# A change to a kernel

A Trainium2 kernel in Tile. Each change is traced through the code before it is run; then its result is given, and at the end why.

## The inputs

From the reference program:

~~~python
D_MODEL = 1024
BATCH = 1
SEQ = 512
DEPTH = 1
N_HEADS = 8
HEAD_DIM = 64
D_ATT = N_HEADS * HEAD_DIM
IDX_HEADS = 8
IDX_DIM = 32
TOPK_MAX = 256
Q_BLOCK = 128
D_RNN = 1024
RNN_BLOCKS = 16
RNN_BW = D_RNN // RNN_BLOCKS
CONV_W = 4
LRU_C = 8.0
D_FF = 2816
EPS = 1e-6
SPLITS = (D_ATT, HEAD_DIM, HEAD_DIM, IDX_HEADS * IDX_DIM, IDX_DIM, IDX_HEADS,
          D_RNN, D_RNN, D_MODEL, D_MODEL)
N_IN = sum(SPLITS)
kernel_name = "hybrid_dsa_rglru_macaron"
_drawn_inputs = setup_inputs
def setup_inputs(seed: int = 0) -> dict:
    key = jax.random.key(seed)
    ks = jax.random.split(key, 24)
    f32 = jnp.float32
    def w(k, shape, fan_in):
        return jax.random.normal(k, shape, f32) * (fan_in ** -0.5)
    def gain(k, shape):
        return 1.0 + 0.01 * jax.random.normal(k, shape, f32)
    u = jax.random.uniform(ks[13], (DEPTH, D_RNN), f32, minval=0.9, maxval=0.999)
    a0 = u ** (1.0 / LRU_C)
    lam = jnp.log(a0) - jnp.log1p(-a0)
    return {
        "x": jax.random.normal(ks[0], (BATCH, SEQ, D_MODEL), f32),
        "ffn1_norm": gain(ks[1], (DEPTH, D_MODEL)),
        "ffn1_wg": w(ks[2], (DEPTH, D_MODEL, D_FF), D_MODEL),
        "ffn1_wu": w(ks[3], (DEPTH, D_MODEL, D_FF), D_MODEL),
        "ffn1_wd": w(ks[4], (DEPTH, D_FF, D_MODEL), D_FF),
        "mix_norm": gain(ks[5], (DEPTH, D_MODEL)),
        "w_in": w(ks[6], (DEPTH, D_MODEL, N_IN), D_MODEL),
        "conv_w": w(ks[7], (DEPTH, CONV_W, D_RNN), CONV_W),
        "conv_b": 0.01 * jax.random.normal(ks[8], (DEPTH, D_RNN), f32),
        "rg_wa": w(ks[9], (DEPTH, RNN_BLOCKS, RNN_BW, RNN_BW), RNN_BW),
        "rg_ba": 0.01 * jax.random.normal(ks[10], (DEPTH, D_RNN), f32),
        "rg_wx": w(ks[11], (DEPTH, RNN_BLOCKS, RNN_BW, RNN_BW), RNN_BW),
        "rg_bx": 0.01 * jax.random.normal(ks[12], (DEPTH, D_RNN), f32),
        "rg_lam": lam,
        "w_att_proj": w(ks[14], (DEPTH, D_ATT, D_MODEL), D_ATT),
        "w_rnn_proj": w(ks[15], (DEPTH, D_RNN, D_MODEL), D_RNN),
        "w_out": w(ks[16], (DEPTH, D_MODEL, D_MODEL), D_MODEL),
        "ffn2_norm": gain(ks[17], (DEPTH, D_MODEL)),
        "ffn2_wg": w(ks[18], (DEPTH, D_MODEL, D_FF), D_MODEL),
        "ffn2_wu": w(ks[19], (DEPTH, D_MODEL, D_FF), D_MODEL),
        "ffn2_wd": w(ks[20], (DEPTH, D_FF, D_MODEL), D_FF),
        "final_norm": gain(ks[21], (D_MODEL,)),
    }
def setup_inputs(seed=0):
    import zlib
    import numpy as np
    out = dict(_drawn_inputs(seed))
    spreads = {}
    factors = {'ffn1_norm': 8.0,
     'mix_norm': 7.183,
     'conv_b': 12.101,
     'rg_ba': 64.0,
     'rg_bx': 64.0,
     'ffn2_norm': 55.463,
     'final_norm': 30.109}
    for name, (base, spread) in spreads.items():
        noise = np.random.default_rng([zlib.crc32(name.encode()), seed]).standard_normal(out[name].shape)
        drawn = base * np.exp(spread * noise) if base else spread * noise
        out[name] = __import__('jax').numpy.asarray(drawn.astype(out[name].dtype))
    for name, factor in factors.items():
        out[name] = (out[name] * factor).astype(out[name].dtype)
    return out
~~~

## The kernel

This version passes the check below. Parts that the changes do not touch are left out, as marked.

~~~python
from contextlib import ExitStack
import numpy as np
import concourse.bass as bass
import concourse.tile as tile
from concourse import mybir
from concourse._compat import with_exitstack
from concourse.masks import make_identity
F32 = mybir.dt.float32
F32R = mybir.dt.float32r
AF = mybir.ActivationFunctionType
ALU = mybir.AluOpType
P = 128
S = 512
D = 1024
KD = D // P
DFF = 2816
KF = DFF // P
NH = 8
HD = 64
TOPK = 128
QB = 128
NQ = S // QB
EPS = 1e-6
NEG = -3.0e38
TAKEN = -3.4e38
SPLIT = -3.2e38
ENGINES = {mybir.EngineType.PE, mybir.EngineType.DVE, mybir.EngineType.Activation, mybir.EngineType.Pool, mybir.EngineType.SP}
CHUNKS = ((0, 7), (7, 14), (14, 22))
EARLY, LATE, SLACK, HEADS = 0.3, 1.0, 1.5, 4
AHEAD = 3
SLACKI = 2.5
GROUP = 2
AS = 3
SLOTS = 60
RAWS = 3
QLAG = 10.0
WARM = 8
HS = S // 2
LEAD = 4
DIRECT = 4
ORDER = """
i0 i1 k0 v0 e0 q0 x0 x1 q1 x2 r1 x3 g0 q2 x4 g1 g2 q3 x5 g3 r2 x6
g4 r3 g5 x7 a0 r4 g6 a1 r5 g7 r6 a2 a3 a4 a5 r7 a6 a7 R0 R1 R2 R3
R4 R5 R6 A0 A1 A2 A3 A4 A5 A6 R7 A7 O0 O1 O2 O3 O4 O5 O6 O7
"""
V_G1, V_GM, V_G2, V_GF = 0, 8, 16, 24
V_CW, V_CB, V_BA, V_BX, V_LAM = 32, 64, 72, 80, 88
NV = 96
class Plan:
    HOP = {"PE": 0.2, "DVE": 0.12, "ACT": 0.12, "POOL": 0.15, "SP": 0.0, "DMA": 0.0}
    SAME = 0.08
    def __init__(self):
        self.clear()
    def clear(self):
        self.time = dict.fromkeys(("PE", "DVE", "ACT", "POOL", "SP", "DMA"), 0.0)
        self.ready, self.read, self.writer, self.table = {}, {}, {}, None
        self.live = {}
    def rewind(self):
        self.time = dict.fromkeys(self.time, 0.0)
        self.ready, self.read, self.writer = {}, {}, {}
    def seen(self, name, by):
        writer = self.writer.get(name)
        if writer is None:
            return -1.0
        return self.ready[name] + ((0.0 if by == "PE" else self.SAME) if writer == by else self.HOP[writer])
    def engine(self, which, engine):
        return Planned(self, which, engine)
    def add(self, which, cost, outs, ins):
        start = self.time[which]
        for i in ins:
            start = max(start, self.seen(i.name, which))
        for o in outs:
            start = max(start, self.ready.get(o.name, -1.0), self.read.get(o.name, -1.0))
        end = self.time[which] = start + cost
        for i in ins:
            self.read[i.name] = max(end, self.read.get(i.name, 0.0))
        for o in outs:
            self.ready[o.name], self.writer[o.name] = end, which
    def copy(self, out, src):
        size = int(np.prod(out.shape)) * 4
        self.add("SP", 0.65, (), (src,))
        if out.shape[0] == P:
            for n in (self.ready, self.read):
                self.time["SP"] = max(self.time["SP"], n.get(out.name, 0.0))
        self.time["DMA"] = max(self.time["DMA"], self.time["SP"]) + size / 3.4e5
        self.writer[out.name] = "DMA"
        self.ready[out.name] = self.read[src.name] = self.time["DMA"] + (3.0 if out.shape[0] == P else QLAG)
    def take(self, tag, tile):
        self.live.setdefault(tag, {})[tile.name] = False
        return tile
    def drop(self, *tiles):
        for held in self.live.values():
            for t in tiles:
                if t.name in held:
                    held[t.name] = True
    def free(self, tag, bufs):
        held, now = self.live.setdefault(tag, {}), self.time["PE"]
        for n in [n for n, dropped in held.items() if dropped and self.read.get(n, 0.0) + 0.2 < now]:
            del held[n]
        return bufs - len(held)
class Planned:
    TABLES = {"Exp": "exp", "Tanh": "exp", "Silu": "silu", "Sqrt": "sqrt", "Sigmoid": "sigmoid"}
    def __init__(self, plan, which, engine):
        self.plan, self.which, self.engine = plan, which, engine
    def cost(self, name, aps, args, summed):
        n = int(np.prod(aps[0].shape[1:]))
        if self.which == "PE":
            if name == "transpose":
                return 0.111
            n = int(np.prod(aps[2].shape[1:]))
            slow = 4 if aps[1].dtype == F32 or n < 256 else 1
            return max(n, 256 if slow == 1 else 128) * slow / 2400 + 0.0133
        if self.which == "ACT":
            table = self.TABLES.get(next((a.name for a in args if isinstance(a, AF)), None))
            held = self.plan.table
            same = not table or table == held or (table == "exp" and "Tanh" in str(args) and held in ("sigmoid", "silu"))
            self.plan.table = held if same else table
            load = 0.0 if same else 1.3
            half = 0.08 * (aps[0].shape[0] < P)
            columns = sum(a.shape[-1] == 1 for a in aps)
            return load + 0.1 + n / 1200 + half + 0.09 * (columns > 0) + 0.06 * (columns > 1) + 0.1 * summed
        if self.which == "DVE":
            fast = name in ("tensor_scalar", "tensor_copy") and all(bass.MemoryType.PSUM not in str(a.space) for a in aps)
            more = 0.06 * any(a.shape[-1] == 1 for a in aps[1:]) + 0.09 * (aps[0].shape[0] < P)
            if name == "max":
                return 0.115 + int(np.prod(aps[1].shape[1:])) / 960
            more += {"match_replace": 0.1, "tensor_tensor_reduce": 0.03, "tensor_tensor_scan": n / 960}.get(name, 0.0)
            return 0.07 + more + n / (1920 if fast else 960)
        return n * {"tensor_scalar": 1.05, "scalar_tensor_tensor": 1.6, "memset": 1.0}.get(name, 2.25) / 1e3
    def dma_start(self, out, src, **kw):
        self.plan.copy(out, src)
        return self.engine.dma_start(out, src, **kw)
    def __getattr__(self, name):
        call = getattr(self.engine, name)
        def emit(*args, **kw):
            given = list(args) + list(kw.values())
            aps = [a for a in given if hasattr(a, "space")]
            outs = aps[:1] + ([kw["accum_out"]] if "accum_out" in kw else [])
            if name == "tensor_tensor_reduce":
                outs.append(args[-1])
            self.plan.add(self.which, self.cost(name, aps, given, "accum_out" in kw), outs, aps[1:])
            return call(*args, **kw)
        return emit
@with_exitstack
def hybrid_kernel(ctx, tc, xt, vec, w1u, w1d, wm, wki, wrg, watt, wrnn, wout, w2u, w2d, out):
    nc = tc.nc
    plan = Plan()
    V, A = plan.engine("DVE", nc.vector), plan.engine("ACT", nc.scalar)
    G, T = plan.engine("POOL", nc.gpsimd), plan.engine("PE", nc.tensor)
    Q = plan.engine("SP", nc.sync)
    const = ctx.enter_context(tc.tile_pool(name="const", bufs=1))
    resid = ctx.enter_context(tc.tile_pool(name="resid", bufs=1))
    big = ctx.enter_context(tc.tile_pool(name="big", bufs=SLOTS))
    ptp = ctx.enter_context(tc.tile_pool(name="ptp", bufs=1))
    raw = ctx.enter_context(tc.tile_pool(name="raw", bufs=RAWS))
    wsp = ctx.enter_context(tc.tile_pool(name="wsp", bufs=3))
    tmp = ctx.enter_context(tc.tile_pool(name="tmp", bufs=4))
    patt = ctx.enter_context(tc.tile_pool(name="patt", bufs=3))
    small = ctx.enter_context(tc.tile_pool(name="small", bufs=4))
    psp = ctx.enter_context(tc.tile_pool(name="psp", bufs=4, space=bass.MemoryType.PSUM))
    f = lambda ap: ap.bitcast(F32)
    cnt = [0]
    moving = {}
    def nm(s):
        cnt[0] += 1
        return f"{s}_{cnt[0]}"
    def slot(dt=F32, name="s"):
        return plan.take("slot", big.tile([P, S], dt, tag="slot", name=nm(name)))
    def work(name="t", cols=S):
        return plan.take("tmp", tmp.tile([P, cols], F32, tag="tmp", name=nm(name)))
    def awork(name="a"):
        return patt.tile([P, S], F32, tag="att", name=nm(name))
    def psum(tag="mm"):
        return psp.tile([P, S], F32, tag=tag, name=nm(tag))
    def psaux():
        return psum("aux")
    vt = const.tile([P, NV], F32, name="vt")
    x = [resid.tile([P, S], F32, name=f"x{k}") for k in range(KD)]
    ident = const.tile([P, P], F32, name="ident")
    mean = const.tile([P, P], F32, name="mean")
    epst = const.tile([P, 1], F32, name="epst")
    acc = resid.tile([P, S], F32, name="acc")
    rstd = resid.tile([P, S], F32, name="rstd")
    def col(base, k):
        return vt[:, base + k:base + k + 1]
    WMAX = KD * P
    def wtiles(cols):
        r = raw.tile([P, WMAX], F32, tag="raw", name=nm("wr"))[:, :cols]
        h = wsp.tile([P, WMAX], F32R, tag="wh", name=nm("wh"))[:, :cols]
        l = wsp.tile([P, WMAX], F32R, tag="wl", name=nm("wl"))[:, :cols]
        return r, h, l
    def wsplit(r, h, l):
        A.activation(h, r, AF.Copy)
        V.tensor_sub(l, r, f(h))
    def wload(src, cols):
        r, h, l = wtiles(cols)
        Q.dma_start(r, src)
        wsplit(r, h, l)
        return h, l
    def mm3(ps, w, c, y, start, stop):
        h, l = w
        yh, yl = y
        T.matmul(ps, h[:, c], yh, start=start, stop=False)
        T.matmul(ps, h[:, c], yl, start=False, stop=False)
        T.matmul(ps, l[:, c], yh, start=False, stop=stop)
    def gemm(ps, w, ys, ks, first=True, last=True, m=P, since=0, upto=None):
        n = len(ks)
        for i, k in list(enumerate(ks))[since:upto]:
            mm3(ps, w, slice(i * m, (i + 1) * m), ys[k], first and i == 0, last and i == n - 1)
    def split(src, h, l):
        A.activation(h, src, AF.Copy)
        V.tensor_sub(l, src, f(h))
    def square(k, sq, E):
        if E is A:
            A.activation(sq, x[k], AF.Square)
        else:
            E.tensor_mul(sq, x[k], x[k])
    def norm_sum(k):
        if k == 0:
            square(k, acc, A)
        else:
            sq = work("sq")
            square(k, sq, A)
            V.tensor_add(acc, acc, sq)
            plan.drop(sq)
    def norm_tile(k, g, sums=True):
        if sums:
            norm_sum(k)
        yh, yl = slot(F32R, "yh"), slot(F32R, "yl")
        A.activation(yh, x[k], AF.Copy, scale=col(g, k))
        V.scalar_tensor_tensor(yl, x[k], col(g, k), f(yh), op0=ALU.mult, op1=ALU.subtract)
        return yh, yl
    def waits(which, *tiles, aux=0, att=0, slots=0, key=None, mm=0, tmps=0):
        return which, tiles, aux, att, slots, key, mm, tmps
    def norm_steps(*sums, blocks=range(NQ)):
        pc, n = psaux(), len(blocks)
        for i, a in enumerate(sums):
            if i:
                yield waits("PE", a)
            for j, b in enumerate(blocks):
                T.matmul(pc[:, j * QB:(j + 1) * QB], a[:, b * QB:(b + 1) * QB], mean, start=i + j == 0,
                         stop=i == len(sums) - 1 and j == n - 1)
        yield waits("ACT", pc)
        sd = small.tile([P, NQ], F32, tag="st", name=nm("sd"))[:, :n]
        A.activation(sd, pc.rearrange("p (b c) -> p b c", c=QB)[:, :n, 0], AF.Sqrt, bias=epst)
        yield waits("DVE", sd)
        rs = small.tile([P, NQ], F32, tag="m8", name=nm("rs"))[:, :n]
        V.reciprocal(rs, sd)
        yield waits("PE", rs)
        pb = psaux()[:, :n * QB]
        for j in range(n):
            T.transpose(pb[:, j * QB:(j + 1) * QB], rs[:, j:j + 1].to_broadcast([P, P]), ident)
        yield waits("ACT", pb)
        A.activation(rstd[:, blocks[0] * QB:(blocks[-1] + 1) * QB], pb, AF.Copy)
    def norm_rest(steps):
        for _ in steps:
            pass
    lo, hi = slice(0, HS), slice(HS, S)
    def moving_operands(g):
        moving.update((n, []) for n in ("n11", "b21", "t2", "t1", "r", "q", "n22"))
        held = []
        for k in ("pth", "ptl"):
            t = ptp.tile([P, NQ * S], F32R, tag=k, name=nm("cm"))
            held.extend(t[:, i * S:(i + 1) * S] for i in range(NQ))
        def rounded(name, src, sign=1.0):
            o = held.pop(0) if len(held) else slot(F32R, "cm")
            moving[name].append(o)
            A.activation(o[:, lo], src, AF.Copy, scale=sign)
            return o, src
        def moved(name, src, soon=False):
            o, _ = rounded(name, src)
            if soon:
                V.tensor_sub(o[:, hi], src, f(o[:, lo]))
                return
            A.activation(o[:, hi], src, AF.Copy, scale=-1.0)
            G.dma_start(o[:, hi], src, accum_op=ALU.add)
        def negated(o, src):
            V.scalar_tensor_tensor(o[:, hi], src, -1.0, f(o[:, lo]), op0=ALU.mult, op1=ALU.subtract)
        for j in range(KD // 2):
            a, b = slot(F32, "ca"), slot(F32, "cb")
            if j % 2 == 0:
                rs, qs = awork("cr"), slot(F32, "cq")
            r, q = (t[:, (lo, hi)[j % 2]] for t in (rs, qs))
            for o, k in ((a, j), (b, j + KD // 2)):
                V.scalar_tensor_tensor(o, x[k], col(g, k), rstd, op0=ALU.mult, op1=ALU.mult)
            n11 = rounded("n11", a[:, lo], -1.0)
            n22 = rounded("n22", b[:, hi], -1.0)
            V.tensor_sub(r, a[:, hi], b[:, hi])
            V.tensor_sub(a[:, hi], a[:, hi], a[:, lo])
            moved("b21", b[:, lo])
            yield
            negated(*n11)
            V.tensor_sub(a[:, lo], b[:, hi], a[:, hi])
            V.tensor_sub(q, b[:, lo], a[:, lo])
            moved("t1", a[:, hi], j == KD // 2 - 1)
            moved("t2", a[:, lo], j == KD // 2 - 1)
            yield
            negated(*n22)
# ... lines 299 to 301 left out
    def ffn_act(pg, pu):
        tg, tu = work("tg"), slot(F32, "h")
        V.tensor_mul(tg, pg, rstd)
        A.activation(tg, tg, AF.Silu)
        V.tensor_mul(tu, pu, rstd)
        V.tensor_mul(tu, tu, tg)
        return tu
    def ffn_up(y, wu, n0, hs, g, waiting=(), given=()):
        H = KD // 2 * P
        f0 = n0 + DIRECT
        count = KF - f0
        ws = []
        direct = [(n, j) for n in range(n0, f0) for j in range(2)]
        raws, split_, sums, gates = list(given), [], [], []
        def fetch():
            if len(raws) < len(direct):
                r = raw.tile([P, WMAX], F32, tag="raw", name=nm("wr"))
                Q.dma_start(r, wu[direct[len(raws)]])
                raws.append(r)
        def prepare_direct():
            r = raws[len(split_)]
            h, l = (wsp.tile([P, WMAX], F32R, tag=t, name=nm(t)) for t in ("wh", "wl"))
            split_.append((h, l))
            A.activation(h, r, AF.Copy)
            yield
            V.tensor_sub(l, r, f(h))
        def results_direct(d):
            n, j = direct[d]
            if j == 0:
                gates.append(work("tg"))
                V.tensor_mul(gates[-1], sums[d], rstd)
                A.activation(gates[-1], gates[-1], AF.Silu)
                yield
            else:
                h = slot(F32, "h")
                V.tensor_mul(h, sums[d], rstd)
                yield
                V.tensor_mul(h, h, gates.pop())
                hs.append(h)
        def together(*steps):
            steps = list(steps)
            while steps:
                for i in list(steps):
                    try:
                        next(i)
                    except StopIteration:
                        steps.remove(i)
        class W:
            pass
        def load(w):
# ... lines 352 to 354 left out
            o.x = raw.tile([P, WMAX], F32, tag="raw", name=nm("wr"))
# ... lines 356 to 372 left out
        def prepare(i):
            p, w = stream[i]
            o = ws[w]
            if i % 2 == 0:
                units.append([wsp.tile([P, WMAX], F32R, tag=t, name=nm(t)) for t in ("wh", "wl")])
# ... lines 378 to 384 left out
            wsplit({1: lambda: o.x[:, :H], 2: lambda: o.x[:, H:], 6: lambda: o.s2, 5: lambda: o.s1, 7: lambda: o.s3,
                    4: lambda: o.a22, 3: lambda: o.s4}[p](), h, l)
        def products(i):
            p, w = stream[i]
            o = ws[w]
            if p == 1:
                o.beta = psum("mm")
            elif p == 2:
                o.p2 = psum("aux")
            elif p == 5:
                o.gamma = psum("aux")
            acc_ = {2: lambda: o.p2, 5: lambda: o.gamma, 3: lambda: o.gamma}.get(p, lambda: o.beta)()[:, lo]
            h, l = (t[:, i % 2 * H:(i % 2 + 1) * H] for t in units[i // 2])
            starts, opens = p in (1, 2, 5), dict(skip_group_check=p not in (1, 2, 5))
            for j in range(KD // 2):
                c = slice(j * P, (j + 1) * P)
                m = moving[{1: "n11", 2: "b21", 6: "t2", 5: "t1", 7: "r", 4: "q", 3: "n22"}[p]][j]
                T.matmul(acc_, h[:, c], m[:, lo], start=starts and j == 0, stop=False, **opens)
                T.matmul(acc_, h[:, c], m[:, hi], start=False, stop=False, **opens)
                T.matmul(acc_, l[:, c], m[:, lo], start=False, stop=j == KD // 2 - 1, **opens)
        def results(i):
            p, w = stream[i]
            o = ws[w]
# ... lines 408 to 435 left out
        with tc.manual_schedule(engines=ENGINES):
# ... lines 437 to 440 left out
            for d, (n, j) in enumerate(direct):
                sums.append(psum(("aux", "mm")[n % 2]))
                if d == 1:
                    norm_rest(norm)
                    hs.extend(ffn_act(*p) for p in waiting)
                gemm(sums[d], split_[d], y, range(KD), last=False, upto=KD // 2)
                steps = [results_direct(d - 1)] if d else []
# ... lines 448 to 483 left out
            results(len(stream) - 1)
    def halve(hs, n):
        if type(hs[n]) is not tuple:
            hh, hl = slot(F32R, "hh"), slot(F32R, "hl")
            split(hs[n], hh, hl)
            hs[n] = hh, hl
    def ffn_down(hs, wd, done, tiles=KD):
        for n in range(tiles):
            po = psum(("mm", "aux")[n % 2])
            if n == 0:
                ws = [wload(wd[n, :, a * P:b * P], (b - a) * P) for a, b in CHUNKS[:2]]
                for k in range(CHUNKS[0][1]):
                    halve(hs, k)
                for i, (a, b) in enumerate(CHUNKS):
                    gemm(po, ws[i], hs, range(a, b), first=a == 0, last=b == KF)
                    if i == 0:
                        a, b = CHUNKS[2]
                        for k in range(CHUNKS[1][0], CHUNKS[1][1]):
                            halve(hs, k)
                        ws.append(wload(wd[n, :, a * P:b * P], (b - a) * P))
                        for k in range(a, b):
                            halve(hs, k)
            else:
                for a, b in CHUNKS:
                    w = wload(wd[n, :, a * P:b * P], (b - a) * P)
                    gemm(po, w, hs, range(a, b), first=a == 0, last=b == KF)
            V.scalar_tensor_tensor(x[n], po, 0.5, x[n], op0=ALU.mult, op1=ALU.add)
            done(n)
# ... lines 512 to 515 left out
    for _ in range(WARM):
        T.matmul(idle_ps[:, :P], mean, mean, start=True, stop=True)
    WS = [wtiles(KD * P) for _ in range(3)]
    WP = [psum() for _ in range(3)]
# ... lines 520 to 522 left out
    warm = small.tile([P, 1], F32, tag="st", name="warm")
    A.activation(warm, epst, AF.Silu)
    CH = 2
# ... lines 526 to 532 left out
    AH = [ptp.tile([P, NQ * S], F32, tag=k, name=nm("ahead")) for k in ("pth", "ptl")]
    AH = [t[:, i * WMAX:(i + 1) * WMAX] for t in AH for i in range(2)]
    for r, src in zip(AH, (w1u[1, 1], w1u[2, 0], w1u[2, 1], w1u[3, 0])):
        Q.dma_start(r, src)
    def given(r):
        h, l = (wsp.tile([P, WMAX], F32R, tag=t, name=nm(t)) for t in ("wh", "wl"))
        wsplit(r, h, l)
        return h, l
# ... lines 541 to 553 left out
    hs = []
# ... lines 555 to 557 left out
    cc = const.tile([P, 8], F32, name="cc")
    lam = vt[:, V_LAM:V_LAM + 8]
    A.activation(z, lam, AF.Abs)
    A.activation(e, z, AF.Exp, scale=-1.0)
    V.tensor_scalar(z, e, 2.0, None, op0=ALU.add)
# ... lines 563 to 571 left out
    V.scalar_tensor_tensor(cc, cc, 2.0, z, op0=ALU.mult, op1=ALU.add)
    V.tensor_scalar(cc, cc, -8.0, None, op0=ALU.mult)
    hb = vt[:, V_BX:V_BX + 8]
    V.tensor_scalar(hb, hb, 0.5, None, op0=ALU.mult)
# ... lines 576 to 578 left out
    def gate_weights(t):
        yield waits("PE", slots=2)
        r, w = slot(F32, "gr")[:, :2 * P], slot(F32R, "gw")
        h, l = w[:, :2 * P], w[:, 2 * P:]
        Q.dma_start(r, wrg[t])
        yield waits("ACT", r)
        A.activation(h, r, AF.Copy)
        yield waits("DVE", h)
        V.tensor_sub(l, r, f(h))
        plan.drop(r)
        rgw[t] = h, l
# ... lines 590 to 593 left out
    AM, ready = {}, set()
    def aux():
        return plan.take("aux", psaux())
    def main():
        return plan.take("mm", psum())
    def att(name):
        return plan.take("att", awork(name))
    def due(item, slack=None):
        if item[0] is None:
            return True
        which, tiles, na, nt, ns, key, nm, nw = item[0]
# ... lines 605 to 616 left out
    def advance(items, item):
        try:
            item[0] = next(item[1])
            return True
        except StopIteration:
            items.remove(item)
            return False
    found = []
    def masks():
        first = slot(F32, "am")
        G.memset(first[:, :QB], 0.0)
        G.affine_select(out=first[:, :QB], in_=first[:, :QB], pattern=[[-1, QB]], base=0,
                        channel_multiplier=1, compare_op=ALU.is_ge, fill=-NEG)
        yield waits("PE", KI, key="KI")
        steps = [(qb, h) for qb in range(1, NQ) for h in range(8)]
        ams, pls, rls = {}, {}, {}
        for n in range(len(steps) + 4):
# ... lines 634 to 662 left out
            if n < len(steps):
                qb, h = steps[n]
                nk = (qb + 1) * QB
                yield waits("PE", QI[h], aux=1, key=h + 1)
                pl = pls[qb, h] = aux()
                T.matmul(pl[:, :nk], QI[h][:, qb * QB:(qb + 1) * QB], KI[:, :nk], start=True, stop=True)
# ... lines 669 to 671 left out
    def top_keys():
        for _ in range(1, NQ):
# ... lines 674 to 678 left out
            for r in range(TOPK // 8):
                m8 = small.tile([P, 8], F32, tag="m8", name=nm("m8"))
# ... lines 681 to 686 left out
    def head(qb, half, j, out, before):
# ... lines 688 to 692 left out
        KH, KL = KV
        vvv = VV[0].rearrange("p (b c) -> p b c", c=P)
        yield waits("PE", QS[h], KL, aux=1)
        sc = aux()
        T.matmul(sc[:, :nw], QS[h][:, qs], KH[:, :nw], start=True, stop=False)
# ... lines 698 to 700 left out
        st = small.tile([P, 4], F32, tag="st", name=nm("st"))
# ... lines 702 to 713 left out
        V.reciprocal(st[:, 2:3], st[:, 1:2])
        yield waits("ACT", st)
        A.activation(pm[:, :nk], pm[:, :nk], AF.Copy, scale=st[:, 2:3])
        yield waits("PE", pm, aux=1)
        pt = aux()
        for b in range(qb + 1):
# ... lines 720 to 722 left out
        if not out:
            out["n"] = 0
            for k in ("pth", "ptl"):
                out[k] = ptp.tile([P, NQ * S], F32R, tag=k, name=nm(k)).rearrange("p (b c) -> p b c", c=S)
# ... lines 727 to 734 left out
        if out["n"] < 4:
            return
        yield waits("PE", ptl, aux=1)
        po = aux()
        for b in range(qb + 1):
            T.matmul(po, vvv[:, b, :], pth[:, b, :], start=b == 0, stop=False)
            T.matmul(po, vvv[:, b, :], ptl[:, b, :], start=False, stop=b == qb)
        if qb == NQ - 1 and half:
            plan.drop(VV[0])
        yield waits("ACT", po, att=1)
        ready.add((qb, half))
        lo = att("lo")
        A.activation(lo[0:64, :], po[64:128, :], AF.Copy)
        yield waits("DVE", lo)
        v4 = lambda ap: ap[0:64, :].rearrange("p (r s c) -> p r s c", r=2, s=2)
        for r in range(2):
# ... lines 751 to 772 left out
    def idle():
        plan.time["PE"] += 3 * S / 2.4e3
        idles.append(1)
        assert len(idles) < 500, [(i[0], i[1]) for i in follow + active]
        tick()
    idles = []
    jobs, lasts = [], {}
    def dense(src, n, ys, then, m=P):
        jobs.append((src, n, ys, then, m))
    def run_jobs():
        raws, ws, begun = [], [], []
        def fetch():
            if len(raws) < len(jobs):
                src, n, _, _, m = jobs[len(raws)][:5]
                t = wtiles(KD * P)
                Q.dma_start(t[0][:, :n * m], src)
                raws.append(t)
        def begin():
            if len(begun) < len(jobs):
                n, m = jobs[len(begun)][1], jobs[len(begun)][4]
                r, h, l = raws[len(begun)]
                if m == P:
                    A.activation(h[:, :n * P], r[:, :n * P], AF.Copy)
                else:
                    v = lambda t, w: t[:, :n * w].rearrange("p (k c) -> p k c", c=w)
                    rv, hv = v(r, m), v(h, P)
                    A.activation(hv[:, :, 0:m], rv, AF.Copy)
                    A.activation(hv[:, :, m:64], rv[:, :, 0:64 - m], AF.Copy)
                begun.append((r, h, l))
        def prepare():
            if len(ws) < len(begun):
                n, m = jobs[len(ws)][1], jobs[len(ws)][4]
                r, h, l = begun[len(ws)]
                if m == P:
                    V.tensor_sub(l[:, :n * P], r[:, :n * P], f(h[:, :n * P]))
                else:
                    v = lambda t, w: t[:, :n * w].rearrange("p (k c) -> p k c", c=w)
                    rv, hv = v(r, m), v(h, P)
                    V.tensor_sub(hv[:, :, 64:64 + m], rv, f(hv[:, :, 0:m]))
                ws.append((h, l))
# ... lines 813 to 847 left out
    wi = const.tile([P, NQ * 8], F32, name="wi")
    KI = slot(F32R, "KI")
    QI = []
    for k in ("pth", "ptl"):
        q = ptp.tile([P, NQ * S], F32R, tag=k, name=nm("QI"))
        QI.extend(q[:, j * S:(j + 1) * S] for j in range(4))
    KV, VV, QS = [], [], []
    gates, ATT, rnn, hrec, RN, SGR, SGA, M, MS, y2 = [], [], [], [], [], [], [], [], [], []
    YN = []
    def index_key(ps):
        yield waits("DVE", rstd, key="norm", tmps=2)
        kw, kl = work("kw"), work("kl")
        V.tensor_mul(kl[:40, :], ps[64:104, :], rstd[64:104, :])
        V.tensor_mul(kw[:40, :], ps[:40, :], rstd[:40, :])
        V.tensor_add(kw[:40, :], kw[:40, :], kl[:40, :])
        plan.drop(ps, kl)
        yield waits("PE", kw, aux=1)
        pw = aux()
        for b in range(NQ):
# ... lines 867 to 875 left out
    def index_query(t):
        def then(ps):
            yield waits("DVE", rstd, key="norm", tmps=1)
            qf = work("qf")
            V.tensor_mul(qf, ps, rstd)
# ... lines 881 to 896 left out
    def normalize():
        yield waits("PE", acc)
        yield from norm_steps(acc)
        ready.add("norm")
        for k in range(KD):
            yield waits("DVE", rstd, tmps=1)
            t = work("yf")
            V.scalar_tensor_tensor(t, x[k], col(V_GM, k), rstd, op0=ALU.mult, op1=ALU.mult)
# ... lines 905 to 911 left out
    def key_value(ps):
        yield waits("DVE", ps, rstd, key="norm", tmps=1)
        kv = work("kv")
        V.tensor_mul(kv, ps, rstd)
        plan.drop(ps)
        yield waits("PE", kv, aux=1, slots=3)
        KH, KL = slot(F32R, "KH"), slot(F32R, "KL")
        KV.extend((KH, KL))
# ... lines 920 to 953 left out
    def recurrent(t):
        def then(ps):
            yield waits("ACT", ps, slots=1)
            xc = slot(F32, "xc")
            A.activation(xc, ps, AF.Identity, scale=col(V_CW + 24, t), bias=col(V_CB, t))
            yield waits("DVE", xc)
            for j in range(3):
                V.scalar_tensor_tensor(xc[:, 3 - j:], ps[:, :S - 3 + j], col(V_CW + 8 * j, t), xc[:, 3 - j:],
                                       op0=ALU.mult, op1=ALU.add)
            plan.drop(ps)
            yield waits("ACT", xc, slots=2)
            xh, xl = slot(F32R, "xh"), slot(F32R, "xl")
            A.activation(xh, xc, AF.Copy)
            yield waits("DVE", xh)
            V.tensor_sub(xl, xc, f(xh))
            while t not in rgw:
                yield waits("SP")
            yield waits("PE", xl, rgw[t][1], mm=2)
            w, pgs = rgw.pop(t), []
            for b in range(2):
                pgs.append(main())
                mm3(pgs[b], w, slice(b * P, (b + 1) * P), (xh, xl), True, True)
            plan.drop(w[0], xh, xl)
            yield waits("ACT", *pgs, slots=2)
            r, i = slot(F32, "r"), slot(F32, "i")
            A.activation(i, pgs[1], AF.Tanh, scale=0.5, bias=hb[:, t:t + 1])
            fn = AF.Identity if t % GROUP < GROUP - 1 else AF.Sigmoid
            A.activation(r, pgs[0], fn, bias=col(V_BA, t))
            plan.drop(*pgs)
            yield waits("DVE", i)
            V.scalar_tensor_tensor(i, i, 1.0, xc, op0=ALU.add, op1=ALU.mult)
            plan.drop(xc)
            gates.append((t, r, i))
# ... lines 987 to 993 left out
            for t_, r, _ in group:
                yield waits("ACT", r, slots=1, tmps=1)
                c = cc[:, t_:t_ + 1]
                th = slot(F32, "th")
                A.activation(th, r, AF.Tanh, scale=c)
                A.activation(r, r, AF.Exp, scale=c)
                a2 = work("a2")
                A.activation(a2, r, AF.Square)
                yield waits("DVE", a2)
                V.scalar_tensor_tensor(th, a2, 1.0, th, op0=ALU.add, op1=ALU.mult)
                plan.drop(a2)
                ths.append(th)
            yield waits("ACT", th)
            for th in ths:
                A.activation(th, th, AF.Sqrt, scale=-1.0)
            for th, (_, r, i) in zip(ths, group):
                yield waits("DVE", i, th)
                V.scalar_tensor_tensor(i, i, 0.5, th, op0=ALU.mult, op1=ALU.mult)
                V.tensor_tensor_scan(th, r, i, 0.0, ALU.mult, ALU.add)
                plan.drop(r, i)
                hrec.append(th)
        return then
    GK, GC = (2 / np.pi) ** 0.5, 0.044715
    def gelu_gate(t):
        def then(ps):
            yield waits("ACT", ps, slots=1, tmps=1)
            ge, gu = slot(F32, "ge"), work("gu")
            A.activation(gu, ps, AF.Square)
            A.activation(ge, ps, AF.Copy)
            plan.drop(ps)
            yield waits("DVE", ge)
            V.scalar_tensor_tensor(gu, gu, 1 / GC, ge, op0=ALU.add, op1=ALU.mult)
            yield waits("ACT", gu)
            A.activation(gu, gu, AF.Tanh, scale=GK * GC)
            yield waits("DVE", gu)
            V.scalar_tensor_tensor(ge, gu, 1.0, ge, op0=ALU.add, op1=ALU.mult)
            plan.drop(gu)
            while len(hrec) <= t:
                yield waits("SP")
            yield waits("DVE", hrec[t])
            V.scalar_tensor_tensor(ge, ge, 0.5, hrec[t], op0=ALU.mult, op1=ALU.mult)
            plan.drop(hrec[t])
            rnn.append(ge)
            if t < KD - 1:
                return
            for ge in rnn:
                yield waits("ACT", ge, slots=2)
                rh, rl = slot(F32R, "rh"), slot(F32R, "rl")
                A.activation(rh, ge, AF.Copy)
                yield waits("DVE", rh)
                V.tensor_sub(rl, ge, f(rh))
                plan.drop(ge)
                RN.append((rh, rl))
        return then
    def merge_gate(SG, early=False):
        def then(ps):
            yield waits("DVE" if early else "ACT", ps, slots=1, **({"key": "norm"} if early else {}))
            sg = slot(F32, "sg")
            SG.append(sg)
            if early:
                V.tensor_mul(sg, ps, rstd)
                yield waits("ACT", sg)
                A.activation(sg, sg, AF.Tanh, scale=0.5)
            else:
                A.activation(sg, ps, AF.Tanh, scale=0.5)
            plan.drop(ps)
        return then
    def merge_rnn(ps):
        m = SGR.pop(0)
        yield waits("DVE", m)
        V.scalar_tensor_tensor(m, m, 1.0, ps, op0=ALU.add, op1=ALU.mult)
        plan.drop(ps)
        M.append(m)
        if len(M) == KD:
            for r in RN:
                plan.drop(*r)
    def merge_att(ps):
        sg = SGA.pop(0)
        yield waits("DVE", sg)
        V.scalar_tensor_tensor(sg, sg, 1.0, ps, op0=ALU.add, op1=ALU.mult)
        plan.drop(ps)
        m = M.pop(0)
# ... lines 1076 to 1078 left out
        mh, ml = slot(F32R, "mh"), slot(F32R, "ml")
        A.activation(mh, sg, AF.Copy)
        yield waits("DVE", mh)
        V.tensor_sub(ml, sg, f(mh))
        plan.drop(sg)
        MS.append((mh, ml))
    def output(t):
        def then(ps):
            V.scalar_tensor_tensor(x[t], ps, 0.5, x[t], op0=ALU.mult, op1=ALU.add)
            plan.drop(ps)
            yield waits("ACT", x[t], slots=2, tmps=1)
            y2.append(norm_tile(t, V_G2))
        return then
    class Late:
        def __init__(self, got):
            self.got = got
        def __getitem__(self, k):
            while len(self.got()) <= k:
                idle()
            return self.got()[k]
    AT = []
    def split_attention():
        while active or todo:
            yield waits("SP")
        for at in ATT:
            yield waits("ACT", at, slots=2)
            h, l = slot(F32R, "ath"), slot(F32R, "atl")
            A.activation(h, at, AF.Copy)
            yield waits("DVE", h)
            V.tensor_sub(l, at, f(h))
            plan.drop(at)
            AT.append((h, l))
    yn = Late(lambda: YN)
    kinds = {
        "i": lambda t: (wm[5 + t], KD, y, index_query(t)),
        "k": lambda t: (wki, KD, y, index_key, 40),
        "v": lambda t: (wm[4], KD, y, key_value),
        "e": lambda t: (wm[31 + t], KD, y, merge_gate(SGR, True)),
        "q": lambda t: (wm[t], KD, yn, query(t)),
        "x": lambda t: (wm[7 + t], KD, yn, recurrent(t)),
        "g": lambda t: (wm[15 + t], KD, yn, gelu_gate(t)),
        "r": lambda t: (wm[31 + t], KD, yn, merge_gate(SGR)),
        "a": lambda t: (wm[23 + t], KD, yn, merge_gate(SGA)),
        "R": lambda t: (wrnn[t], KD, Late(lambda: RN), merge_rnn),
        "A": lambda t: (watt[t], 4, Late(lambda: AT), merge_att),
        "O": lambda t: (wout[t], KD, Late(lambda: MS), output(t)),
    }
    order = ORDER.split()
    for job in order:
        dense(*kinds[job[0]](int(job[1:])))
    order = dict((job, n) for n, job in enumerate(order))
    jobs[0] += (normalize,)
    jobs[order["R1"]] += (split_attention,)
    for t in range(KD):
        jobs[max(0, order[f"x{t}"] - AHEAD)] += (lambda t=t: gate_weights(t),)
    lasts[max(n for job, n in order.items() if job[0] in "ikve")] = y
    lasts[max(n for job, n in order.items() if job[0] in "qxgra")] = YN
    with tc.manual_schedule(engines=ENGINES):
        run_jobs()
    hs = []
    ffn_up(y2, w2u, 0, hs, V_G2)
    def done(n):
        sq = acc if n == 0 else work("sq")
        square(n, sq, A)
        if n:
            V.tensor_add(acc, acc, sq)
        if n % 3 == 2:
            G.tensor_scalar(x[n], x[n], col(V_GF, n), 0.0, op0=ALU.mult, op1=ALU.add)
    ffn_down(hs, w2d, done, KD - 1)
    n, e = KD - 1, x[KD - 1]
    po = psum()
    for a, b in CHUNKS[:-1]:
        w = wload(w2d[n, :, a * P:b * P], (b - a) * P)
        gemm(po, w, hs, range(a, b), first=a == 0, last=b == CHUNKS[-1][0])
    V.scalar_tensor_tensor(e, po, 0.5, e, op0=ALU.mult, op1=ALU.add)
    a, b = CHUNKS[-1]
    w = wload(w2d[n, :, a * P:b * P], (b - a) * P)
    last = work("last")
    halves = [slice(h * S // 2, (h + 1) * S // 2) for h in range(2)]
    steps = []
    for h in range(2):
        steps.append(norm_steps(acc, last, blocks=(2 * h, 2 * h + 1)))
        next(steps[h])
    pos = [psum()[:, :S // 2] for _ in halves]
    def products(h, i, j):
        for k in range(a + i, min(a + j, b)):
            mm3(pos[h], w, slice((k - a) * P, (k - a + 1) * P), [t[:, halves[h]] for t in hs[k]], k == a, k == b - 1)
    def squares(h):
        c = halves[h]
        V.scalar_tensor_tensor(e[:, c], pos[h], 0.5, e[:, c], op0=ALU.mult, op1=ALU.add)
        V.tensor_mul(last[:, c], e[:, c], e[:, c])
    def finish(h, k):
        c = halves[h]
        if k % 2 or k == 0:
            o[h] = slot(F32, "o")
        oc = o[h].rearrange("p (k c) -> p k c", k=2)
        dst = oc[:, 1 - k % 2, :]
        if k % 3 == 2:
            G.tensor_mul(dst, x[k][:, c], rstd[:, c])
        else:
            V.scalar_tensor_tensor(dst, x[k][:, c], col(V_GF, k), rstd[:, c], op0=ALU.mult, op1=ALU.mult)
        if k in (0, KD - 1):
            Q.dma_start(out[k][:, c], dst)
        elif k % 2 == 0:
            Q.dma_start(out[k - 1:k + 1, :, c].rearrange("k p c -> p k c"), oc)
    o = {}
    with tc.manual_schedule(engines=ENGINES):
        products(0, 0, b)
        squares(0)
        products(1, 0, 3)
        next(steps[0])
        next(steps[0])
        next(steps[0])
        products(1, 3, 5)
        next(steps[0])
        norm_rest(steps[0])
        products(1, 5, b)
        finish(0, 0)
        squares(1)
        for k in range(1, 5):
            finish(0, k)
        next(steps[1])
        next(steps[1])
        next(steps[1])
        norm_rest(steps[1])
        for k in range(5, KD):
            finish(0, k)
        for k in range(KD):
            finish(1, k)
def _tiles(w, kt, m=P):
    k, n = w.shape
    return w.reshape(kt, P, n // m, m).transpose(2, 1, 0, 3).reshape(n // m, P, kt * m)
def _cols(v):
    return v.reshape(-1, KD, P).transpose(2, 0, 1).reshape(P, -1)
def _layout(i):
    up = lambda g, u: np.stack([_tiles(g[0], KD), _tiles(u[0], KD)], axis=1)
    down = lambda d: _tiles(d[0], KF)
    w = i["w_in"][0]
    rg = np.zeros((KD, 2, 64, 2, 2, 64), np.float32)
    for n, g in enumerate(("rg_wa", "rg_wx")):
        for b in range(2):
            rg[:, b, :, n, b] = i[g][0].reshape(KD, 2, 64, 64)[:, b]
    rg = rg.reshape(KD, P, 2 * P)
    vec = np.concatenate(
        [_cols(i[n]) for n in ("ffn1_norm", "mix_norm", "ffn2_norm", "final_norm")]
        + [_cols(i["conv_w"][0]), _cols(i["conv_b"][0]), _cols(i["rg_ba"][0]), _cols(i["rg_bx"][0]), _cols(i["rg_lam"][0])], axis=1)
    return {
        "xt": i["x"][0].T.reshape(KD, P, S),
        "vec": vec,
        "w1u": up(i["ffn1_wg"], i["ffn1_wu"]),
        "w1d": down(i["ffn1_wd"]),
        "wm": _tiles(np.concatenate([w[:, :896], w[:, 936:]], axis=1), KD),
        "wki": _tiles(w[:, 896:936], KD, 40)[0],
        "wrg": rg,
        "watt": _tiles(i["w_att_proj"][0], 4),
        "wrnn": _tiles(i["w_rnn_proj"][0], KD),
        "wout": _tiles(i["w_out"][0], KD),
        "w2u": up(i["ffn2_wg"], i["ffn2_wu"]),
        "w2d": down(i["ffn2_wd"]),
    }
def kernel(**inputs):
    import concourse.bacc as bacc
    from concourse.bass_utils import run_bass_kernel_spmd as run
    arrays = {k: np.ascontiguousarray(v) for k, v in _layout({k: np.asarray(v) for k, v in inputs.items()}).items()}
    nc = bacc.Bacc("TRN2", target_bir_lowering=False, num_devices=1)
    args = [nc.dram_tensor(k, v.shape, mybir.dt.from_np(v.dtype), kind="ExternalInput").ap() for k, v in arrays.items()]
    args.append(nc.dram_tensor("out", (KD, P, S), F32, kind="ExternalOutput").ap())
    with tile.TileContext(nc) as tc:
        hybrid_kernel(tc, *args)
    r = run(nc, [arrays], core_ids=[0])
    return np.ascontiguousarray(r.results[0]["out"].reshape(D, S).T)[None]
~~~

## The check

Each version is built for the chip and then run in the instruction-level simulator with its race detector on. The run must end, and the outputs must be finite and agree with the reference within bounds. A version can fail by a data race, a semaphore race, a deadlock, NaN or inf, wrong values, a read of memory that it has not written, or a refusal by the build. The simulator fills memory that was never written with NaN and refuses most reads of bytes that still belong to an earlier tile. Tile gives a tile its slot at its first write; tiles of one tag take their slots in the order in which the code first writes them, while other ready work may be reordered; a deadlock over slots is found when the kernel is built.

## Change 1, to the kernel above

~~~diff
--- before.py
+++ after.py
@@ -37,6 +37,7 @@
 WARM = 8
 HS = S // 2
 LEAD = 4
+APART = 10
 DIRECT = 4
 ORDER = """
 i0 i1 k0 v0 e0 q0 x0 x1 q1 x2 r1 x3 g0 q2 x4 g1 g2 q3 x5 g3 r2 x6
@@ -142,8 +143,10 @@
             return call(*args, **kw)
         return emit
 @with_exitstack
-def hybrid_kernel(ctx, tc, xt, vec, w1u, w1d, wm, wki, wrg, watt, wrnn, wout, w2u, w2d, out):
+def hybrid_kernel(ctx, tc, xt, vec, w1u, w1d, wm, wki, wrg, watt, wrnn, wout, w2u, w2d, both):
     nc = tc.nc
+    out = both[0].rearrange("(k p c) -> k p c", k=KD, p=P)
+    turned_out = both[1].rearrange("(j p c) -> j p c", j=2, p=P)
     plan = Plan()
     V, A = plan.engine("DVE", nc.vector), plan.engine("ACT", nc.scalar)
     G, T = plan.engine("POOL", nc.gpsimd), plan.engine("PE", nc.tensor)
@@ -1142,69 +1145,81 @@
         square(n, sq, A)
         if n:
             V.tensor_add(acc, acc, sq)
-        if n % 3 == 2:
-            G.tensor_scalar(x[n], x[n], col(V_GF, n), 0.0, op0=ALU.mult, op1=ALU.add)
+        A.activation(x[n], x[n], AF.Copy, scale=col(V_GF, n))
     ffn_down(hs, w2d, done, KD - 1)
     n, e = KD - 1, x[KD - 1]
-    po = psum()
-    for a, b in CHUNKS[:-1]:
-        w = wload(w2d[n, :, a * P:b * P], (b - a) * P)
-        gemm(po, w, hs, range(a, b), first=a == 0, last=b == CHUNKS[-1][0])
+    po, ws = psum(), []
+    for a, b in CHUNKS:
+        ws += [(wload(w2d[n, :, a * P:b * P], (b - a) * P), i) for i in range(b - a)]
+    for k in range(APART):
+        w, i = ws[k]
+        mm3(po, w, slice(i * P, (i + 1) * P), hs[k], k == 0, k == APART - 1)
     V.scalar_tensor_tensor(e, po, 0.5, e, op0=ALU.mult, op1=ALU.add)
-    a, b = CHUNKS[-1]
-    w = wload(w2d[n, :, a * P:b * P], (b - a) * P)
-    last = work("last")
-    halves = [slice(h * S // 2, (h + 1) * S // 2) for h in range(2)]
-    steps = []
-    for h in range(2):
-        steps.append(norm_steps(acc, last, blocks=(2 * h, 2 * h + 1)))
-        next(steps[h])
-    pos = [psum()[:, :S // 2] for _ in halves]
-    def products(h, i, j):
-        for k in range(a + i, min(a + j, b)):
-            mm3(pos[h], w, slice((k - a) * P, (k - a + 1) * P), [t[:, halves[h]] for t in hs[k]], k == a, k == b - 1)
-    def squares(h):
-        c = halves[h]
-        V.scalar_tensor_tensor(e[:, c], pos[h], 0.5, e[:, c], op0=ALU.mult, op1=ALU.add)
+    last, scaled = work("last"), work("eg")
+    steps = norm_steps(acc, last, blocks=(0, 1))
+    next(steps)
+    pc = psaux()
+    for j in range(2):
+        T.matmul(pc[:, j * QB:(j + 1) * QB], acc[:, (2 + j) * QB:(3 + j) * QB], mean, start=j == 0, stop=False)
+    pos = [psum()[:, :HS] for _ in range(2)]
+    def products(h, a, b):
+        for k in range(a, b):
+            w, i = ws[k]
+            mm3(pos[h], w, slice(i * P, (i + 1) * P), [t[:, (lo, hi)[h]] for t in hs[k]], k == APART, k == KF - 1)
+    def squares(c, ps):
+        V.scalar_tensor_tensor(e[:, c], ps, 0.5, e[:, c], op0=ALU.mult, op1=ALU.add)
         V.tensor_mul(last[:, c], e[:, c], e[:, c])
-    def finish(h, k):
-        c = halves[h]
+    def finish(k):
         if k % 2 or k == 0:
-            o[h] = slot(F32, "o")
-        oc = o[h].rearrange("p (k c) -> p k c", k=2)
+            o.append(slot(F32, "o"))
+        oc = o[-1].rearrange("p (k c) -> p k c", k=2)
         dst = oc[:, 1 - k % 2, :]
-        if k % 3 == 2:
-            G.tensor_mul(dst, x[k][:, c], rstd[:, c])
+        if k < KD - 1:
+            V.tensor_mul(dst, x[k][:, lo], rstd[:, lo])
         else:
-            V.scalar_tensor_tensor(dst, x[k][:, c], col(V_GF, k), rstd[:, c], op0=ALU.mult, op1=ALU.mult)
+            V.scalar_tensor_tensor(dst, x[k][:, lo], col(V_GF, k), rstd[:, lo], op0=ALU.mult, op1=ALU.mult)
         if k in (0, KD - 1):
-            Q.dma_start(out[k][:, c], dst)
+            Q.dma_start(out[k], dst)
         elif k % 2 == 0:
-            Q.dma_start(out[k - 1:k + 1, :, c].rearrange("k p c -> p k c"), oc)
-    o = {}
+            Q.dma_start(out[k - 1:k + 1].rearrange("k p c -> p k c"), oc)
+    turned = {}
+    def turn(k, j, src):
+        if k % 4 == 0:
+            turned[j, k // 4] = psum(("mm", "aux")[j == 1 and k == 4])
+        T.transpose(turned[j, k // 4][:, k % 4 * QB:(k % 4 + 1) * QB], src[:, (2 + j) * QB:(3 + j) * QB], ident)
+    o = []
     with tc.manual_schedule(engines=ENGINES):
-        products(0, 0, b)
-        squares(0)
-        products(1, 0, 3)
-        next(steps[0])
-        next(steps[0])
-        next(steps[0])
-        products(1, 3, 5)
-        next(steps[0])
-        norm_rest(steps[0])
-        products(1, 5, b)
-        finish(0, 0)
-        squares(1)
-        for k in range(1, 5):
-            finish(0, k)
-        next(steps[1])
-        next(steps[1])
-        next(steps[1])
-        norm_rest(steps[1])
-        for k in range(5, KD):
-            finish(0, k)
-        for k in range(KD):
-            finish(1, k)
+        products(0, APART, KF)
+    if True:
+        squares(lo, pos[0])
+        products(1, APART, APART + 3)
+        for _ in range(3):
+            next(steps)
+        products(1, APART + 3, APART + 5)
+        norm_rest(steps)
+        products(1, APART + 5, KF)
+        for k in range(KD - 3):
+            finish(k)
+        squares(hi, pos[1])
+        A.activation(scaled[:, hi], e[:, hi], AF.Copy, scale=col(V_GF, n))
+        for k, j in [(k, j) for j in range(2) for k in range(KD - 1)]:
+            if (k, j) == (3, 1):
+                for i in range(2):
+                    T.matmul(pc[:, i * QB:(i + 1) * QB], last[:, (2 + i) * QB:(3 + i) * QB], mean, start=False, stop=i == 1)
+            turn(k, j, x[k])
+        for j in range(2):
+            turn(n, j, scaled)
+        sd, rs = (small.tile([P, NQ], F32, tag=t, name=nm("sd"))[:, :2] for t in ("st", "m8"))
+        A.activation(sd, pc.rearrange("p (b c) -> p b c", c=QB)[:, :2, 0], AF.Sqrt, bias=epst)
+        V.reciprocal(rs, sd)
+        ot = [slot(F32, "ot") for _ in range(4)]
+        for j in range(2):
+            V.tensor_scalar(ot[2 * j], turned[j, 0], rs[:, j:j + 1], None, op0=ALU.mult)
+            A.activation(ot[2 * j + 1], turned[j, 1], AF.Copy, scale=rs[:, j:j + 1])
+            for i in range(2):
+                Q.dma_start(turned_out[j, :, i * S:(i + 1) * S], ot[2 * j + i])
+        for k in range(KD - 3, KD):
+            finish(k)
 def _tiles(w, kt, m=P):
     k, n = w.shape
     return w.reshape(kt, P, n // m, m).transpose(2, 1, 0, 3).reshape(n // m, P, kt * m)
@@ -1242,8 +1257,9 @@
     arrays = {k: np.ascontiguousarray(v) for k, v in _layout({k: np.asarray(v) for k, v in inputs.items()}).items()}
     nc = bacc.Bacc("TRN2", target_bir_lowering=False, num_devices=1)
     args = [nc.dram_tensor(k, v.shape, mybir.dt.from_np(v.dtype), kind="ExternalInput").ap() for k, v in arrays.items()]
-    args.append(nc.dram_tensor("out", (KD, P, S), F32, kind="ExternalOutput").ap())
+    args.append(nc.dram_tensor("out", (2, D * S // 2), F32, kind="ExternalOutput").ap())
     with tile.TileContext(nc) as tc:
         hybrid_kernel(tc, *args)
     r = run(nc, [arrays], core_ids=[0])
-    return np.ascontiguousarray(r.results[0]["out"].reshape(D, S).T)[None]
+    first, second = r.results[0]["out"].reshape(2, D * S // 2)
+    return np.concatenate([first.reshape(D, HS).T, second.reshape(HS, D)])[None]
~~~

### Trace

1. The diff in order.
 - New constant `APART = 10`.
 - `both` replaces `out`; `out` is a view [8,128,256] of row 0 and `turned_out` a view [2,128,1024] of row 1.
 - `done` scales each `x[n]` in place on ScalarE for n = 0..6.
 - The last down tile loads weights into a list `ws` (tags `raw`, `wh`, `wl`) and sums k = 0..9 into `po` (tag `mm`).
 - `steps` covers blocks 0 and 1. A second `pc` (tag `aux`) holds the sums of blocks 2 and 3, and `pos` is two half-width `mm` tiles.
 - `finish` handles only `lo`; `turn` transposes `hi` into `turned` PSUM tiles.
 - `manual_schedule` now wraps only `products(0, APART, KF)`, and the rest sits under `if True:`.
 - The host joins both output rows.

2. Output views. 8·128·256 = 262144 = D·S/2, and 2·128·1024 = 262144. `turned_out[j, :, i*S:(i+1)*S]` is [128,512], matching `ot`. Row j·128+p is token 256+j·128+p, and columns are features. `second.reshape(HS, D)` reads exactly that, and `first.reshape(D, HS).T` gives tokens 0..255. The concatenation has shape [512,1024].

3. Scaling. Does the sum of squares see the scaled `x[n]`? `square(n, sq, A)` is written before `A.activation(x[n], x[n], AF.Copy, scale=col(V_GF, n))`, and Tile orders the write after that read. `finish` multiplies k < 7 by `rstd` only, while k = 7 still gets `col(V_GF, k)`. Each gain is applied once.

4. The loads. The lines are `for a, b in CHUNKS:` and `ws += [(wload(w2d[n, :, a * P:b * P], (b - a) * P), i) for i in range(b - a)]`. How many `wload` calls run? The call is inside the comprehension's element expression, so Python evaluates it once per i: 7 + 7 + 8 = 22 calls rather than 3. Every call runs `wtiles`, so it makes a new `raw`, `wh` and `wl` tile, issues a DMA, and writes `h` and `l` in `wsplit`. The values are right, because each copy holds its whole chunk and index i picks the correct columns. `raw` is released after its own `wsplit`, so its three slots rotate.

5. The `wh`/`wl` slots. Pool `wsp` has `bufs=3` per tag. Call the tiles W0..W21. W0, W1 and W2 take the slots, and W3's first write needs W0 released. W0's only reader is `mm3(po, w, ..., hs[k], k == 0, ...)` at k = 0, which needs nothing from W3. So the matmul runs, W0 frees, and W3 follows. The middle trip k = 5 is the same: W5 frees for W8. The last trip k = 9 frees W9. Although all 22 writes precede the matmuls in code, the free scheduler may interleave them across engines. This first stretch drains, leaving W10, W11 and W12 in the slots.

6. The second stretch. `products(0, APART, KF)` reads W10..W21 for `pos[0]`, and `products(1, ...)` reads the same W10..W21 again for `pos[1]`. W10's last reader is therefore in `products(1, APART, APART + 3)`.
 - `products(0)` at k = 10, 11, 12: operands are resident and the matmuls run. None of the three tiles is released, since each still has a reader in `products(1)`.
 - k = 13 needs W13. Its first write (`A.activation(h, r, AF.Copy)`) needs a `wh` slot, which requires W10's release, which requires `products(1)` at k = 10.

7. Can `products(1)` at k = 10 run before `products(0)` at k = 13? The first call stands in `with tc.manual_schedule(engines=ENGINES):`, where PE is one of the engines; the second is in code after that block. If the block holds its place in PE order, the cycle is closed: `products(0)` k = 13 → W13 → slot of W10 → `products(1)` k = 10 → after the block. If the block only orders its own instructions and lets later PE work pass, `products(1)` at k = 10..12 has its operands and its own `mm` slot and could free the tiles. The builder's treatment of later work relative to a manual block is not in the printed code. The plain reading is that a manual block keeps the written order, so later matmuls do not enter it.

8. PSUM tags, four slots each. For `mm`: `po`, `pos[0]`, `pos[1]`, `turned[0,0]`, then `turned[0,1]` takes the slot of `po` (released after the first update of `e`) and `turned[1,0]` that of `pos[0]` (released after `squares(lo, pos[0])`). For `aux`: the `pc` of `steps`, the second `pc`, `pb` and `turned[1,1]`. No cycle arises here.

9. Accumulation in the second `pc`. The matmul at j = 0 has `start=True` and clears the bank's bits. j = 1 writes clear bits and overwrites, and the later `last` matmuls add. The Trainium skill's PSUM page states this bank-wide clear and per-column behaviour. The transposes go to other banks, so they do not clear these bits.

10. The turned half. Column 0 of each `pc` block is the token's mean square on its own partition, so `rs[:, j:j + 1]` is a legal per-partition scalar for block 2+j. `tensor_scalar` and `A.activation` read PSUM and write SBUF, which both engines may do. All eight transposes are written for each j: k = 0..6 from `x[k]`, and k = 7 from `scaled[:, hi]`, which the ScalarE line writes first. Every column of `ot` is defined.

11. `finish`. k = 0 uses half 1 of the first `o`. k = 1,2, 3,4 and 5,6 share tiles, with the pair DMA at even k. k = 7 uses half 0 of the fifth. `o[-1]` is unaffected by the four `ot` tiles allocated between k = 4 and k = 5. Slots: 44 for `hs` plus at most 9, under 60.

12. Weighing. Arithmetic, layout, PSUM and operands hold. The fault is step 4's call inside the comprehension: twelve weight tiles must all stay live across `products(0)` for reuse in `products(1)`, with three slots. Given the manual block's order, the fourth of them can never be written. The forecast is a deadlock over `wh` slots found at build. The remaining chance of passing rests on the scheduler letting `products(1)` into the middle of the manual block.

Verdict before the run: it deadlocks (chance of passing: 14 in 100).

### Result

The version passed the check.

## Why change 1 passed

A near version deadlocked:

~~~text
DeadlockException: Deadlock detected!
Tile wh_1910_10865 (needed by I-10868, InstActivation from kernel.py::143) is waiting for a slot of tag 'wh' of pool 'wsp' (bufs=3); all of that tag's slots are held by wh_1901_10847, wh_1904_10853, wh_1907_10859.
Tile wr_1918_10882 (needed by I-10885, InstDMACopy from kernel.py::133) is waiting for a slot of tag 'raw' of pool 'raw' (bufs=3); all of that tag's slots are held by wr_1909_10864, wr_1912_10870, wr_1915_10876.
If the tiles on a line above must be live at the same time, raise bufs= for their tag or give some of them another tag.
  line 1260, in kernel: with tile.TileContext(nc) as tc:
~~~

From that version to this one:

~~~diff
--- before.py
+++ after.py
@@ -1191,4 +1191,5 @@
     with tc.manual_schedule(engines=ENGINES):
         products(0, APART, KF)
+    if True:
         squares(lo, pos[0])
         products(1, APART, APART + 3)
~~~

The place most likely to break is the set of weight copies shared by `products(0, APART, KF)` and `products(1, ...)`. `wload` stands inside the comprehension, so there is one `wh`/`wl` pair per k, 22 in all. Pool `wsp` has three slots per tag, and each pair from k = 10 on has readers in both halves.

In the near version both halves stood inside `tc.manual_schedule(engines=ENGINES)`. Matmuls kept in written order run `products(0)` to the end before `products(1)` starts. The fourth pair then needs a slot that only a later matmul frees. The message fits: `wh_1910` waits while `wh_1901`, `wh_1904` and `wh_1907` hold all slots. The names step by three, one `wtiles` call each, so these are consecutive copies, likely those for k = 13 and k = 10, 11, 12. `wr_1918` waits behind `wr_1909`, `wr_1912` and `wr_1915`, likely as a consequence.

The only differing line, `if True:`, takes `products(1)` out of the block. Its ready matmuls for k = 10..12 may then go ahead of `products(0)` at k = 13 and free the slots; `pos[0]` and `pos[1]` are separate PSUM tiles. The rule, that a manual block orders its own instructions and does not hold back ready work written after it, is inferred from the two runs. The passing schedule itself is not printed.

On a chip. No chip run of this version is shown, and a pass in the simulator leaves that open.

The trace in hindsight. Step 7 went wrong. It set out both readings and then chose "The plain reading is that a manual block keeps the written order, so later matmuls do not enter it." Order inside the block was stretched, without a check, to the code after it. Step 12 repeats the error as "twelve weight tiles must all stay live". With the halves interleaved, three are enough.

The printed text left the other reading open. `with tc.manual_schedule(engines=ENGINES):` covers one call, and the rest stands under `if True:`. The check's text says that ready work may be reordered, with only tiles of one tag first written in code order. W10 to W12 come before W13 in that order, and `products(1)` at k = 10..12 needs nothing first written after them except `pos[1]`, for which an `mm` slot is free. So a feasible order was available, provided the block does not hold later work back.

Steps 4 to 6 counted the copies and slots correctly, and the near version's message fits them. Step 5's "only reader" is not exact: `V.tensor_sub(l, r, f(h))` in `wsplit` also reads each `wh` tile, but it needs nothing from a later weight tile and so adds no cycle. Step 12 carried no second fault.

To carry over. When a change moves one of two passes over the same rotating weight tiles out of a manual-schedule block, check whether the second pass's matmuls, now free, can run early enough to release slots that the first pass needs. Do not assume that the block also fixes the order of work written after it.
